# GLA diagonal and finest-level score sums moved to column-tiled fp32 matmuls, with read-ahead in the background fills and a split final output

A Trainium2 kernel in Tile, reviewed for correctness before it was run.

## The reference

~~~python
import jax, jax.numpy as jnp
from jax import lax
import numpy as np
D_MODEL = 2048
BATCH = 1
SEQ = 1024
DEPTH = 1
PLE_DIM = 256
D_MIX = D_MODEL
D_GLA = D_MIX // 2
D_SB = D_MIX - D_GLA
GLA_HEADS = 4
GLA_DK = (D_GLA // 2) // GLA_HEADS
GLA_DV = D_GLA // GLA_HEADS
GLA_GATE_RANK = 16
GLA_TAU = 16.0
GLA_CHUNK = 64
SB_HEADS = 8
SB_DH = D_SB // SB_HEADS
SB_BLOCK = 128
EPS = 1e-6
GLA_QK = GLA_HEADS * GLA_DK
SPLITS = [GLA_QK, GLA_QK, D_GLA, D_GLA, GLA_GATE_RANK, D_SB, D_SB, D_SB, D_SB]
D_IN = sum(SPLITS)
kernel_name = "hybrid_gla_stickbreaking_parallel_heads"
def rmsnorm(x, g):
    xf = x.astype(jnp.float32)
    return xf * lax.rsqrt(jnp.mean(xf * xf, axis=-1, keepdims=True) + EPS) * g.astype(jnp.float32)
def gla_chunked(q, k, v, log_a):
    B, S, H, dk = q.shape
    dv = v.shape[-1]
    C = GLA_CHUNK
    n = S // C
    def to_chunks(t):
        return t.astype(jnp.float32).reshape(B, n, C, H, t.shape[-1]).transpose(1, 0, 3, 2, 4)
    qc = to_chunks(q) * (dk ** -0.5)
    kc = to_chunks(k)
    vc = to_chunks(v)
    bc = jnp.cumsum(to_chunks(log_a), axis=3)
    causal = jnp.tril(jnp.ones((C, C), dtype=bool))[None, None, :, :, None]
    def step(state, inp):
        qi, ki, vi, bi = inp
        inter = jnp.einsum('bhcd,bhde->bhce', qi * jnp.exp(bi), state)
        diff = bi[:, :, :, None, :] - bi[:, :, None, :, :]
        decay = jnp.exp(jnp.where(causal, diff, -jnp.inf))
        scores = jnp.einsum('bhid,bhjd,bhijd->bhij', qi, ki, decay)
        intra = jnp.einsum('bhij,bhje->bhie', scores, vi)
        b_last = bi[:, :, -1:, :]
        new_state = state * jnp.exp(b_last)[:, :, 0, :, None] + jnp.einsum(
            'bhcd,bhce->bhde', ki * jnp.exp(b_last - bi), vi)
        return new_state, inter + intra
    s0 = jnp.zeros((B, H, dk, dv), jnp.float32)
    _, out = lax.scan(step, s0, (qc, kc, vc, bc))
    return out.transpose(1, 0, 3, 2, 4).reshape(B, S, H, dv)
def stick_breaking(q, k, v):
    S = q.shape[2]
    scale = q.shape[-1] ** -0.5
    qf, kf, vf = (t.astype(jnp.float32) for t in (q, k, v))
    outs = []
    for blk in range(S // SB_BLOCK):
        t0 = blk * SB_BLOCK
        t1 = t0 + SB_BLOCK
        z = jnp.einsum('bhtd,bhsd->bhts', qf[:, :, t0:t1], kf[:, :, :t1]) * scale
        t_idx = jnp.arange(t0, t1)[:, None]
        s_idx = jnp.arange(t1)[None, :]
        before = s_idx < t_idx
        log_keep = jnp.where(before, jax.nn.log_sigmoid(-z), 0.0)
        suffix = lax.cumsum(log_keep, axis=3, reverse=True) - log_keep
        w = jnp.where(before, jnp.exp(jax.nn.log_sigmoid(z) + suffix), 0.0)
        outs.append(jnp.einsum('bhts,bhsd->bhtd', w, vf[:, :, :t1]))
    return jnp.concatenate(outs, axis=2)
def setup_inputs(seed: int = 0) -> dict:
    key = jax.random.key(seed)
    ks = jax.random.split(key, 12)
    f32 = jnp.float32
    x = jax.random.normal(ks[0], (BATCH, SEQ, D_MODEL), f32)
    p = jax.random.normal(ks[1], (DEPTH, BATCH, SEQ, PLE_DIM), f32)
    g_pre = 1.0 + 0.02 * jax.random.normal(ks[2], (DEPTH, D_MODEL), f32)
    w_in = jax.random.normal(ks[3], (DEPTH, D_MODEL, D_IN), f32) * D_MODEL ** -0.5
    w_a2 = jax.random.normal(ks[4], (DEPTH, GLA_GATE_RANK, GLA_QK), f32) * GLA_GATE_RANK ** -0.5
    b_a = 0.1 * jax.random.normal(ks[5], (DEPTH, GLA_QK), f32)
    g_gla_head = 1.0 + 0.02 * jax.random.normal(ks[6], (DEPTH, GLA_DV), f32)
    w_out = jax.random.normal(ks[7], (DEPTH, D_MIX, D_MODEL), f32) * D_MIX ** -0.5
    g_post = 1.0 + 0.02 * jax.random.normal(ks[8], (DEPTH, D_MODEL), f32)
    w_ple_gate = jax.random.normal(ks[9], (DEPTH, D_MODEL, D_MODEL), f32) * D_MODEL ** -0.5
    b_ple_gate = 0.02 * jax.random.normal(ks[10], (DEPTH, D_MODEL), f32)
    w_ple_proj = jax.random.normal(ks[11], (DEPTH, PLE_DIM, D_MODEL), f32) * PLE_DIM ** -0.5
    return {"x": x, "p": p, "g_pre": g_pre, "w_in": w_in, "w_a2": w_a2, "b_a": b_a,
            "g_gla_head": g_gla_head, "w_out": w_out, "g_post": g_post,
            "w_ple_gate": w_ple_gate, "b_ple_gate": b_ple_gate, "w_ple_proj": w_ple_proj}
def reference(x, p, g_pre, w_in, w_a2, b_a, g_gla_head, w_out, g_post,
              w_ple_gate, b_ple_gate, w_ple_proj):
    B, S, _ = x.shape
    out_dtype = x.dtype
    h_res = x.astype(jnp.float32)
    offsets = np.cumsum(SPLITS)[:-1].tolist()
    for i in range(DEPTH):
        h = rmsnorm(h_res, g_pre[i])
        u = h @ w_in[i].astype(jnp.float32)
        (gq, gk, gv, g_gate, g_lr, sq, sk, sv, s_gate) = jnp.split(u, offsets, axis=-1)
        log_a = jax.nn.log_sigmoid(g_lr @ w_a2[i].astype(jnp.float32) + b_a[i]) / GLA_TAU
        o_gla = gla_chunked(gq.reshape(B, S, GLA_HEADS, GLA_DK),
                            gk.reshape(B, S, GLA_HEADS, GLA_DK),
                            gv.reshape(B, S, GLA_HEADS, GLA_DV),
                            log_a.reshape(B, S, GLA_HEADS, GLA_DK))
        o_gla = rmsnorm(o_gla, g_gla_head[i]).reshape(B, S, D_GLA) * jax.nn.silu(g_gate)
        def heads(t):
            return t.reshape(B, S, SB_HEADS, SB_DH).transpose(0, 2, 1, 3)
        o_sb = stick_breaking(heads(sq), heads(sk), heads(sv))
        o_sb = o_sb.transpose(0, 2, 1, 3).reshape(B, S, D_SB) * jax.nn.silu(s_gate)
        mix = jnp.concatenate([o_gla, o_sb], axis=-1) @ w_out[i].astype(jnp.float32)
        h_res = h_res + rmsnorm(mix, g_post[i])
        gate = jax.nn.sigmoid(h_res @ w_ple_gate[i].astype(jnp.float32) + b_ple_gate[i])
        h_res = h_res + gate * (p[i].astype(jnp.float32) @ w_ple_proj[i].astype(jnp.float32))
    return h_res.astype(out_dtype)
_drawn_inputs = setup_inputs
def setup_inputs(seed=0):
    import zlib
    import numpy as np
    out = dict(_drawn_inputs(seed))
    spreads = {}
    factors = {}
    for name, (base, spread) in spreads.items():
        noise = np.random.default_rng([zlib.crc32(name.encode()), seed]).standard_normal(out[name].shape)
        drawn = base * np.exp(spread * noise) if base else spread * noise
        out[name] = __import__('jax').numpy.asarray(drawn.astype(out[name].dtype))
    for name, factor in factors.items():
        out[name] = (out[name] * factor).astype(out[name].dtype)
    return out
~~~

## The kernel before

This version passed the check below.

Parts that the change does not touch are left out, as marked.

~~~python
from collections import deque
import functools
import heapq
import itertools
import numpy as np
import concourse.bass as bass
from concourse import mybir
from concourse._compat import with_exitstack
F32 = mybir.dt.float32
F32R = mybir.dt.float32r
U8 = mybir.dt.uint8
U16 = mybir.dt.uint16
QT = 256
AF = mybir.ActivationFunctionType
ALU = mybir.AluOpType
P = 128
D = 2048
T = 1024
HT = 512
KT = D // P
HALVES = (0, 1)
GLA_HEADS = 4
SB_HEADS = 8
DK = 128
TAU = 16.0
EPS = 1e-6
PLE = 256
LEVELS = (64, 32, 16, 8, 4, 2, 1)
OFF_GQ, OFF_GK, OFF_GV, OFF_GG, OFF_LR = 0, 512, 1024, 2048, 3072
OFF_SQ, OFF_SK, OFF_SV, OFF_SG = 3088, 4112, 5136, 6160
def unit_offsets():
    offs = []
    for h in range(GLA_HEADS):
        offs += [OFF_GK + P * h, OFF_GQ + P * h, OFF_GV + 2 * P * h, OFF_GV + 2 * P * h + P]
    for h in range(SB_HEADS):
        offs += [OFF_SK + P * h, OFF_SQ + P * h, OFF_SV + P * h]
    return offs
RATE_GLA = 1.0
W0, W1, WT = 3, 7, (1, 3, 2, 2, 2, 2, 3, 0)
RATE_SB = 0.9
W3 = 4
V_MID, V_END, VW = ("X", "X"), ("E", "E"), 3
L1, L2, PERIOD = 8, 8, 5
W = 2 * HT
KP = KT // 2
LAG = 10
RATE_BG = 0.5
RATE_TAIL = 1.1
LAST_11 = 4
PACE_QKV, PACE_TAIL = 15, 4
@with_exitstack
def layer(ctx, tc, xT, w_in, w_gate, w_lr, w_a2, b_a, g_pre, g_head, w_out, g_post,
          w_g, b_g, w_p, pT, ident, masks, sel_in, out):
    nc = tc.nc
    V, A, G, PE = nc.vector, nc.scalar, nc.gpsimd, nc.tensor
    dma = nc.sync.dma_start
    dma2 = nc.sync.dma_start
    const = ctx.enter_context(tc.tile_pool(name="const", bufs=1))
    def gap(pool, n):
        pool.tile([P, n // 4], F32, name=f"gap{len(gaps)}")
        gaps.append(n)
    gaps = []
    gap(const, 128)
    act = ctx.enter_context(tc.tile_pool(name="act", bufs=1))
    top = ctx.enter_context(tc.tile_pool(name="top", bufs=1, side="right"))
    gap(top, 224)
    w_open = tc.tile_pool(name="w", bufs=4, side="right")
    wpool = w_open.__enter__()
    dram = ctx.enter_context(tc.tile_pool(name="dram", bufs=1, space=bass.MemoryType.DRAM))
    psum = ctx.enter_context(tc.tile_pool(name="psum", bufs=1, space=bass.MemoryType.PSUM))
# ... lines 71 to 74 left out
    def ps(tag):
        bufs = {"dn": 4, "z": 2, "t": 1, "o": 1}[tag]
        return psum.tile([P, HT], F32, tag=tag, name=nm(tag), bufs=bufs)
    def load_const(ap, dt=F32):
        t = const.tile(list(ap.shape), dt, name=nm("c"))
# ... lines 80 to 86 left out
    gpre_s = const.tile(list(g_pre.shape), F32, name=nm("c"))
    G.dma_start(gpre_s, g_pre)
    gap(const, 192)
    ones_r = const.tile([P, P], F32R, name="ones_r")
    def split(hi, lo, src, eng=None):
        A.activation(hi, src, AF.Copy)
        (eng or V).tensor_tensor(lo, src, f(hi), op=ALU.subtract)
    def raw_tile():
        return wpool.tile([P, HT], F32, tag="raw", name=nm("raw"), bufs=2)
# ... lines 96 to 98 left out
    def wload(src):
        n = src.shape[-1]
        with tc.high_priority(offset=700):
            raw = new_raw[turn_raw[0] % len(new_raw)]()
            turn_raw[0] += 1
            hi = wpool.tile([P, HT], F32R, tag="hi", name=nm("hi"))
            lo = wpool.tile([P, HT], F32R, tag="lo", name=nm("lo"))
# ... lines 106 to 108 left out
    def act_wide(hf, kp):
        return (act.tile([P, W], F32R, tag=f"h{hf}_{kp}", name=nm("ah")),
                act.tile([P, W], F32R, tag=f"l{hf}_{kp}", name=nm("al")))
    def part(t, k):
        return t[:, (k % 2) * HT:(k % 2 + 1) * HT]
    def front(t):
# ... lines 115 to 120 left out
    def times(out, a, b):
        V.tensor_tensor(out, a, b, op=ALU.mult)
    def parts(pairs):
        return [tuple(part(t, i) for t in pair) for pair in pairs for i in range(2)]
    def dense(wsrc, acts, halves, evac):
# ... lines 126 to 144 left out
    pace = [0, PACE_QKV]
    def advance(queue):
        while queue:
            if next(queue[0], None) is not None:
                return True
            queue.popleft()
        return False
    def step():
        advance(urgent)
        pace[0] += 1
# ... lines 155 to 157 left out
        while rate[0] >= 1.0:
            rate[0] -= 1.0
            advance(jobs)
    def column_sums(z, src, hi, lo):
        split(hi, lo, src)
        mm(z, ones_r, hi, True, False)
# ... lines 164 to 175 left out
    def new_rstd(hf):
        return const.tile([P, HT], F32, tag=f"rstd{hf}", name=nm("rstd"))
# ... lines 178 to 185 left out
    with tc.tile_pool(name="start", bufs=1) as sp:
        ones = sp.tile([P, P], F32, name="ones")
# ... lines 188 to 192 left out
        lr_raw = sp.tile([P, KT, 16], F32, name="lr_raw")
        lr_w = sp.tile([P, KT, 32], F32, name="lr_w")
# ... lines 195 to 197 left out
        def square(hf, k, raw):
# ... lines 199 to 202 left out
            sq = sp.tile([P, HT], F32, tag=f"sq{hf}", name=nm("sq"), bufs=2)
# ... lines 204 to 211 left out
        for q in range(4):
            w = [wload(w_in[n, q]) for n in range(2)]
            for kk in range(4):
                k = 4 * q + kk
                for hf in HALVES:
                    raw = sp.tile([P, HT], F32, tag="xraw", name=nm("xraw"), bufs=20)
# ... lines 218 to 249 left out
    o_d = [[dram.tile([P, W], F32, name=f"o_d{kp}_{hf}") for kp in range(KP)] for hf in HALVES]
    og_d = [[dram.tile([P, W], F32, name=f"og_d{n}_{hf}") for n in range(KP)] for hf in HALVES]
    keep = ctx.enter_context(tc.tile_pool(name="keep", bufs=1, reuse_waits="tile"))
    with tc.tile_pool(name="att", bufs=1, reuse_waits="tile") as ap:
        BUFS = {"u": 12, "E": 2, "X": 2, "s": 2, "q": 1, "v": 1, "b": 1, "st": 2, "o": 1, "eb": 4}
        GLA_BUFS = {"a2": 1, "a2c": 2, "sg": 1, "lr": 1, "kt": 1, "o2": 1, "mask": 1}
        SB_BUFS = {"E2": 2, "s2": 2, "X2": 1}
        own = [tc.tile_pool(name="gla", bufs=1, reuse_waits="tile")]
        own.append(own[0].__enter__())
        def to_sb():
            own[0].__exit__(None, None, None)
            own[0] = tc.tile_pool(name="sb", bufs=1, reuse_waits="tile")
            own[1] = own[0].__enter__()
        def at(tag, shape=(P, HT), dt=F32):
            pool, bufs = (ap, BUFS[tag]) if tag in BUFS else (own[1], {**GLA_BUFS, **SB_BUFS}[tag])
            return pool.tile(list(shape), dt, tag=tag, name=nm(tag), bufs=bufs)
# ... lines 266 to 274 left out
        pick = const.tile([P, 4], F32, name="pick")
        gap(const, 224)
        V.tensor_copy(pick, sel[:, P:P + 4])
        def evac_plain(dst, scale=None, paired=True):
            def scaled(out, a, b):
                V.scalar_tensor_tensor(out, a, scale, b, op0=ALU.mult, op1=ALU.mult)
# ... lines 281 to 287 left out
            return go
        def evac_turned(dst, parts):
            def go(hf, p):
                vt = at("v")
# ... lines 292 to 298 left out
            return go
        def turn_by_dma(src, n, mid, tag):
            pl = at(mid, (P, 2 * n), U16)
            A.activation(pl.rearrange("p (two n) -> p two n", two=2),
# ... lines 303 to 305 left out
            return tt.rearrange("p (two c t) -> p two c t", two=2, t=P)
        def turn(vt, dst, parts):
            w = turn_by_dma(vt, HT, V_MID[parts - 1], V_END[parts - 1])
            for _ in range(VW):
# ... lines 310 to 314 left out
            yield 1
        def view(t, start, *dims):
            return bass.AP(t.tensor, t.offset + start, [t.ap[0]] + [list(d) for d in dims])
        def keys(t, hl):
# ... lines 319 to 338 left out
        def gla(h, kp, qp, vp):
# ... lines 340 to 345 left out
            for hf in HALVES:
# ... lines 347 to 363 left out
                A.activation(qe, b, AF.Exp, scale=1.0 / TAU)
                if not eb_gap:
                    eb_gap.append(gap(ap, 128))
                eb = at("eb", (P, 4))
                V.tensor_copy(eb.rearrange("p (s c) -> p s c", s=2), view(qe, P - 1, (P + 1, 2), (P, 2)))
                ke = at("E")
                V.tensor_tensor(four(ke), view(b, P - 1, (P + 1, 2), (P, 2), (0, P)), four(b), op=ALU.subtract)
                A.activation(ke, ke, AF.Exp, scale=1.0 / TAU)
                V.tensor_tensor(ke, ke, k, op=ALU.mult)
                G.tensor_tensor(qe, qe, q, op=ALU.mult)
                for _ in range(W0):
                    yield 1
                def factors(hl):
                    ref = view(b, hl - 1, (QT + 1, 2), (2 * hl, P // hl), (0, hl))
                    e = at("E")
                    V.tensor_tensor(keys(e, hl), ref, keys(b, hl), op=ALU.subtract)
                    V.tensor_tensor(queries(e, hl), queries(b, hl), ref, op=ALU.subtract)
                    A.activation(e, e, AF.Exp, scale=1.0 / TAU)
                    x = at("X")
                    times(view(x, 0, (hl, 2), (2 * hl, P // hl), (1, hl)), keys(e, hl), keys(k, hl))
                    times(x[:, QT:].rearrange("p (s n h) -> p s n h", s=2, h=hl), queries(e, hl), queries(q, hl))
                    return x
                def put(li, z):
                    hl = LEVELS[li]
                    m = mask_s[:, QT * li:QT * (li + 1)]
                    V.copy_predicated(queries(sc, hl), *(t.rearrange("p (s n h) -> p s n h", s=2, h=hl)
                                                         for t in (m, z[:, :QT])))
                def level(li, x):
                    z = ps("z")
                    to, moving = (t.rearrange("p (s j m) -> p s j m", s=2, j=2) for t in (z[:, :QT], x[:, QT:]))
                    for j in range(2):
                        mm(to[:, :, j], ch(x, j), moving[:, :, j], True, True)
                    put(li, z)
                def sums(src):
                    n = src.shape[-1]
                    hi, lo = at("X", dt=F32R), at("E", dt=F32R)
                    split(hi[:, :n], lo[:, :n], src)
                    return hi[:, :n], lo[:, :n]
                def add_up(hi, lo):
                    n = hi.shape[-1]
                    z = ps("z")
                    mm(z[:, :n], ones_r, hi, True, False)
                    mm(z[:, :n], ones_r, lo, False, True)
                    return z
                def prep_diag():
                    e = at("E")
                    V.tensor_tensor(e, k, q, op=ALU.mult)
                    return sums(e)
                def put_diag(x):
                    c4 = "p (c t) -> p c t"
                    V.copy_predicated(sc.rearrange(c4, c=4),
                                      mask_s[:, 7 * QT:7 * QT + P].rearrange(c4, c=1).to_broadcast([P, 4, P]),
                                      add_up(*x).rearrange(c4, c=4))
                def prep_one():
                    e = at("E", (P, QT))
                    e4 = e.rearrange("p (s n h) -> p s n h", s=2, h=1)
                    V.tensor_tensor(e4, queries(b, 1), keys(b, 1), op=ALU.subtract)
                    A.activation(e, e, AF.Exp, scale=1.0 / TAU)
                    times(e4, e4, keys(k, 1))
                    times(e4, e4, queries(q, 1))
                    return sums(e)
                terms = [(prep_diag, put_diag)]
                for li in range(6):
                    terms.append((functools.partial(factors, LEVELS[li]), functools.partial(level, li)))
                terms.append((prep_one, lambda x: put(6, add_up(*x))))
                def turn_keys():
                    tp = ps("t")
                    for c in range(4):
                        PE.transpose(ch(tp, c), ch(ke, c), idn)
                    ket = at("kt")
                    A.activation(ket, tp, AF.Copy)
                    return ket
                def states(chunks):
                    ds = ps("t")
                    todo = [c for c in chunks if (hf, c) != (1, 2)]
                    for i, c in enumerate(todo):
                        for dv in range(2):
                            mm(ch(ds, 2 * i + dv), ch(ket, c), ch(vp[dv][hf], c), True, True)
                    for i, c in enumerate(todo):
                        S, d = at(next(state_tags), (P, 256)), ds[:, 256 * i:256 * i + 256]
                        if Ss[-1] is None:
                            A.activation(S, d, AF.Copy)
                        else:
                            V.scalar_tensor_tensor(S, Ss[-1], eb[:, c:c + 1], d, op0=ALU.mult, op1=ALU.add)
                        Ss.append(S)
                xs = [terms[0][0]()]
                for _ in range(W1):
                    yield 1
                for i in range(len(terms)):
                    if i + 1 < len(terms):
                        xs.append(terms[i + 1][0]())
                    for _ in range(WT[i]):
                        yield 1
                    if i == 0:
                        ket = turn_keys()
                    terms[i][1](xs[i])
                    if i == 4:
                        states((0, 1))
                yield 1
                ot = (at("o"), at("o2"))
                for pr in range(2):
                    op = ps("o").rearrange("p (v t) -> p v t", v=2)
                    for c in ((0, 1), (3, 2))[pr]:
                        S = Ss.pop(0)
                        for dv in range(2):
                            reg = ch(op[:, dv], c % 2)
                            mm(reg, ch(vp[dv][hf], c), ch(sc, c), True, S is None)
                            if S is not None:
                                mm(reg, ch(S, dv), ch(qe, c), False, True)
                    if pr == 0:
                        states((3, 2))
                    for dv in range(2):
                        A.activation((back if pr else front)(ot[dv]), op[:, dv], AF.Copy)
                    for _ in range(2 - pr):
                        yield 1
# ... lines 479 to 488 left out
                tags = iter("XEXEX")
                rsqrt_mean(sq, 256, r, lambda dt=F32: at(next(tags), dt=dt))
                for dv in range(2):
                    V.scalar_tensor_tensor(ot[dv], ot[dv], ghead_s[:, dv:dv + 1], r,
                                           op0=ALU.mult, op1=ALU.mult)
                    dma2(part(o_d[hf][h], dv), ot[dv])
        def sb():
            scale = float(P) ** -0.5
# ... lines 497 to 510 left out
            for h in range(SB_HEADS):
# ... lines 512 to 528 left out
                def scores(hf, qi, c0):
                    S = (4 * hf + qi + 1) * P
# ... lines 531 to 557 left out
                    return turn_by_dma(sg, n, "X2", tag), n
                def turned(out, g, parts):
                    wt = at("v")
                    to = wt.bitcast(U16).rearrange("p (i j t two) -> p two i j t", i=2, j=2, two=2)
# ... lines 562 to 569 left out
                    out.extend((wh, wl, n))
                def values(h, vp, accum, item, g, last, w):
                    hf, pr, c0 = item
                    if hf not in accum:
# ... lines 574 to 629 left out
        sx_d = {n: [dram.tile([P, W], F32, name=f"{n}x_d{i}") for i in range(4)] for n in ("S1", "S2", "S3", "S4")}
# ... lines 631 to 687 left out
        u1_d = dram.tile([P, W], F32, name="u1_d")
        c11_d = [dram.tile([P, W], F32, name=f"c11_d{i}") for i in range(4)]
        g_sets = {"S1": [], "S2": []}
        def x_set(name, hf):
            def load(k):
                t = at("u")
                dma2(t, part(sx_d[name][k // 2], k))
# ... lines 695 to 697 left out
            for k in range(8):
# ... lines 699 to 705 left out
                yield 1
        def small_product(a, src, evac):
            p = ps("dn")
            for q in range(2):
                hi, lo = wload(part(src, q))
                for kk in range(4):
                    k = 4 * q + kk
                    sl = slice(kk * P, (kk + 1) * P)
                    ah, al = a[k]
                    mm(p, hi[:, sl], ah, k == 0, False)
                    mm(p, lo[:, sl], ah, False, False)
                    mm(p, hi[:, sl], al, False, k == 7)
                    if k % 2:
                        step()
            with tc.high_priority(offset=300):
                evac(p)
        u1_s = {}
        def keep_u1(j):
            def go(p):
                if j < 6:
                    if j % 2 == 0:
                        u1_s[j // 2] = keep.tile([P, W], F32, tag="ar", name=nm("ar"), bufs=3)
                    A.activation(part(u1_s[j // 2], j), p, AF.Copy)
                    return
                u1_s[j] = at("u")
                A.activation(u1_s[j], p, AF.Copy)
                dma2(part(u1_d, j), u1_s[j])
            return go
        def keep_11(j, new):
            def go(p):
                t = new()
                V.tensor_tensor(t, p, part(u1_s[j // 2], j) if j < 6 else u1_s[j], op=ALU.add)
                dma2(part(c11_d[j // 2], j), t)
            return go
        while beside:
            advance(beside)
        rate[1], pace[1] = RATE_TAIL, PACE_TAIL
        beside.append(x_set("S2", 1))
        for j in range(8):
            small_product(x_act[0][:8], w_gate[0, 0, j], keep_u1(j))
        while beside:
            advance(beside)
        beside.append(x_set("S1", 0))
        pace[1] = 2
        order_11 = (6, 7, 0, 1, 2, 3, 4, 5)
        for j in order_11[:8 - LAST_11]:
            small_product(x_act[0][8:], w_gate[1, 0, j], keep_11(j, lambda: at("u")))
        while urgent or jobs or beside:
            advance(beside)
            advance(urgent) or advance(jobs)
        own[0].__exit__(None, None, None)
    mp = ctx.enter_context(tc.tile_pool(name="mix", bufs=1, reuse_waits="tile"))
    late = [None]
    def mt(tag, bufs, n=W, dt=F32, name=None):
        pool = keep if tag == "ar" else mp if tag in ("wr", "wh", "wl", "cw") else late[0]
        return pool.tile([P, n], dt, tag=tag, name=nm(name or tag), bufs=bufs)
    cw = {}
    def at_cw(j):
        if j % 2 == 0:
            cw[0] = mt("cw", 1)
        return part(cw[0], j)
    for j in order_11[8 - LAST_11:]:
        small_product(x_act[0][8:], w_gate[1, 0, j], keep_11(j, lambda: at_cw(j)))
    w_open.__exit__(None, None, None)
    late[0] = ctx.enter_context(tc.tile_pool(name="late", bufs=1, reuse_waits="tile", side="right"))
    if True:
        slots = [[(1, kp) for kp in range(4, 8)], [(1, kp) for kp in range(4)], [(0, kp) for kp in range(4)]]
        def drams(name, n):
            return [dram.tile([P, W], F32, name=f"{name}{i}") for i in range(n)]
        def state(which):
            return [act.tile([P, W], F32, tag=f"{which}0_{kp}", name=nm("st")) for kp in range(4, 8)]
        def to_slot(s, i, raw):
            pair = act_wide(*slots[s][i])
            split(*pair, raw)
            return pair
        spare = itertools.cycle((("ar", 3), ("ar", 3), ("ar", 3), ("cw", 1)))
        def staged(src):
            t = mt(*next(spare))
            dma2(t, src)
            return t
        def job(gen):
            jobs.append(gen)
        def drain():
            while jobs:
                advance(jobs)
        def add(dst, a, b):
            V.tensor_tensor(dst, a, b, op=ALU.add)
        def sub(dst, a, b):
            V.tensor_tensor(dst, a, b, op=ALU.subtract)
        def wload2(src):
            raw = mt("wr", 5)
            dma(raw, src)
            return raw
        def wsplit(raw):
            hi, lo = mt("wh", 3, dt=F32R), mt("wl", 3, dt=F32R)
            split(hi, lo, raw)
            return hi, lo
        ahead = functools.partial(tc.high_priority, offset=700)
        soon = functools.partial(tc.high_priority, offset=300)
        def product(a, w, mid=None, at=4):
            p = ps("dn")
            hi, lo = w
            for k in range(8):
                sl = slice(k * P, (k + 1) * P)
                ah, al = a[k]
                mm(p, hi[:, sl], ah, k == 0, False)
                mm(p, lo[:, sl], ah, False, False)
                mm(p, hi[:, sl], al, False, k == 7)
                if mid and k == at:
                    mid()
                step()
            return p
        st_u, st_v = state("h"), state("l")
        def u(j):
            return part(st_u[j // 2], j)
        def v(j):
            return part(st_v[j // 2], j)
        sets = {}
        def fill(name, slot, make):
            pairs = []
            for i in range(4):
                raw = make(i)
                yield 1
                pairs.append(to_slot(slot, i, raw))
                yield 1
            sets[name], sets[name + " pairs"] = parts(pairs), pairs
        def plain(src):
            return lambda i: staged(src[i])
        def both(a, b, op):
            def make(i):
                x, y = staged(a[i]), staged(b[i])
                op(x, x, y)
                return x
            return make
        def sums_12():
            s1, s2 = [], []
            for i in range(4):
                a, b = staged(og_d[1][i]), staged(og_d[1][i + 4])
                add(a, a, b)
                hi, lo = sets["A11 pairs"][i]
                add(b, f(hi), f(lo))
                sub(b, b, a)
                dma2(s2_d[i], b)
                yield 1
                s2.append(to_slot(1, i, b))
                yield 1
                s1.append(to_slot(2, i, a))
                yield 1
            sets["S1"], sets["S2"] = parts(s1), parts(s2)
        rate[1] = RATE_BG
        m_d, s2_d, t2_d, t3_d = drams("m_d", 4), drams("s2_d", 4), drams("t2_d", 8), drams("t3_d", 8)
        c_d = [drams(f"c{hf}_d", KP) for hf in HALVES]
        h_d = [drams(f"h{hf}_d", KP) for hf in HALVES]
        squared = {}
        def squares(hf, c):
            if hf not in squared:
                squared[hf] = mt("acc", 1)
                A.activation(squared[hf], c, AF.Square)
                return
            sq = mt("sq", 1)
            A.activation(sq, c, AF.Square)
            add(squared[hf], sq, squared[hf])
        r = {}
        def norm(hf):
            with tc.high_priority(offset=600):
                r[hf] = new_rstd(hf)
                s0, s1 = part(squared[hf], 0), part(squared[hf], 1)
                add(s0, s0, s1)
                hl = mt("sq", 1, dt=F32R)
                z = ps("z")
                column_sums(z, s0, part(hl, 0), part(hl, 1))
                V.tensor_scalar(s1, z, 1.0 / D, EPS, op0=ALU.mult, op1=ALU.add)
                A.activation(s0, s1, AF.Ln)
# ... lines 879 to 883 left out
                V.tensor_tensor(t, s0, t, op=ALU.mult)
        def stream(hf, kp, c):
            x = staged(xT[hf, kp])
            for n in (2 * kp, 2 * kp + 1):
# ... lines 888 to 892 left out
        wide = {}
        def gate(n, hf, p, other):
            key = n // 8, hf
            if n % 2 == 0:
# ... lines 897 to 902 left out
            finish(z, hf, n // 2)
        def finish(z, hf, kp):
            o, g = staged(o_d[hf][kp]), mt("sq", 1)
            z3 = z.rearrange("p (a t) -> p a t", a=2)
# ... lines 907 to 934 left out
        job(fill("S4", 2, plain(sx_d["S4"])))
        job(gates_11())
        for j in range(8):
            with ahead():
# ... lines 939 to 945 left out
        for j in range(8):
            with ahead():
                w = wsplit(wload2(t3_d[j]))
            p = product(sets["S3"], w)
            gate(j, 1, p, u(j))
            gate(8 + j, 1, p, v(j))
        drain()
        job(fill("A11", 0, plain(og_d[0])))
        for j in range(8):
            with ahead():
                w = wsplit(wload2(w_gate[1, 1, j]))
            p = product(sets["S4"], w)
            gate(8 + j, 0, p, v(j))
        drain()
        st_u, st_v = state("h"), state("l")
        job(sums_12())
        for j in range(8):
            with ahead():
                w = wsplit(wload2(w_out[0, 0, j]))
            p = product(sets["A11"], w)
            with soon():
                A.activation(u(j), p, AF.Copy)
                if j % 2:
                    A.dma_start(m_d[j // 2], st_u[j // 2])
        drain()
        job(fill("S3", 0, both(og_d[1], og_d[0], sub)))
        for j in range(8):
            with ahead():
                b11, t1, t2 = (wload2(w_out[kh, nh, j]) for kh, nh in ((0, 0), (0, 1), (1, 1)))
                sub(t1, t1, b11)
                sub(t2, t1, t2)
                w2, w1 = wsplit(t2), wsplit(t1)
                add(b11, b11, t2)
                dma2(t2_d[j], t2)
                dma2(t3_d[j], b11)
            p = product(sets["S2"], w2)
            with soon():
                add(u(j), p, u(j))
            p = product(sets["S1"], w1)
            with soon():
                add(v(j), p, u(j))
        drain()
        job(fill("A22", 1, plain(og_d[1][4:])))
        job(fill("A12", 2, plain(og_d[0][4:])))
        for j in range(8):
            with ahead():
                w = wsplit(wload2(t3_d[j]))
            p = product(sets["S3"], w)
            with soon():
                if j % 2 == 0:
                    c = mt("ev", 3)
                add(part(c, j), p, v(j))
                add(u(j), p, u(j))
                if j % 2:
                    dma2(c_d[1][4 + j // 2], c)
                    squares(1, c)
        drain()
        job(fill("S4", 0, both(og_d[0][4:], s2_d, add)))
        for j in range(8):
            with ahead():
                t4, t2 = wload2(w_out[1, 0, j]), wload2(t2_d[j])
                add(t4, t4, t2)
                w = wsplit(t4)
            p = product(sets["A22"], w)
            with soon():
                add(u(j), p, u(j))
                if j % 2:
                    squares(1, st_u[j // 2])
        drain()
        def stream_1(half, slot):
            pairs = []
            for i in range(4):
                c = staged(c_d[1][4 + i]) if half else st_u[i]
                yield from stream(1, 4 * half + i, c)
                pairs.append(to_slot(slot, i, c))
                yield 1
            sets[half] = parts(pairs)
        norm(1)
        job(stream_1(0, 1))
        for j in range(8):
            with ahead():
                w = wsplit(wload2(w_out[1, 0, j]))
            p = product(sets["A12"], w)
            with soon():
                if j % 2 == 0:
                    c = staged(m_d[j // 2])
                add(part(c, j), p, part(c, j))
                if j % 2:
                    dma2(c_d[0][j // 2], c)
                    squares(0, c)
        drain()
        job(stream_1(1, 2))
        for j in range(8):
            with ahead():
# ... lines 1040 to 1047 left out
        def load_p(hf):
            raw = staged(pT[hf])
            hi, lo = mt("sq", 1, dt=F32R, name="ph"), mt("acc", 1, dt=F32R, name="pl")
            split(hi, lo, raw)
            p_act[hf] = parts([(hi, lo)])
        turns = [(j, 1) for j in range(16)] + [(n, 0) for j in range(8) for n in (8 + j, j)]
        w_ready = {}
        def prepare(i):
            if i < len(turns) and turns[i] not in w_ready:
                with ahead():
                    wr, wh, wl = mt("pr", 2, 256), mt("ph", 2, 256, F32R), mt("pl", 2, 256, F32R)
                    dma2(wr, w_p[turns[i][0]])
                    split(wh, wl, wr)
                w_ready[turns[i]] = wh, wl
        def embed(n, hf):
            def go():
                if hf not in p_act:
                    load_p(hf)
                i = turns.index((n, hf))
                prepare(i)
                prepare(i + 1)
                wh, wl = w_ready[n, hf]
                z = ps(next(pw_tags))
                for k in range(2):
                    sl = slice(k * P, (k + 1) * P)
                    ah, al = p_act[hf][k]
                    mm(z, wh[:, sl], ah, k == 0, False)
                    mm(z, wl[:, sl], ah, False, False)
                    mm(z, wh[:, sl], al, False, k == 1)
                pw[n, hf] = z
                prepare(i + 2)
            return go
        def gated(n, hf, p, other, last=False):
            key = n // 8, hf
            if n % 2 == 0:
                wide[key] = mt("ev", 3)
                res[key] = staged(h_d[hf][n // 2])
            t, h = part(wide[key], n), res[key]
            add(t, p, other)
            g = mt("g", 1, HT)
            A.activation(g, t, AF.Sigmoid, bias=bg_s[:, n:n + 1])
            V.tensor_tensor(t, pw.pop((n, hf)), g, op=ALU.mult)
            if last:
                add(t, t, part(h, n))
                dma2(part(out[hf, n // 2], n), t)
            elif n % 2:
                add(wide[key], wide[key], h)
                dma2(out[hf, n // 2], wide[key])
        def stream_0():
            norm(0)
            load_p(1)
            s2 = []
            for i in range(4):
                c = staged(c_d[0][i])
                yield from stream(0, i, c)
                yield from stream(0, i + 4, st_v[i])
                a = staged(h_d[1][i])
                add(st_v[i], st_v[i], c)
                sub(a, a, st_v[i])
                yield 1
                s2.append(to_slot(0, i, a))
                yield 1
            sets["S2"], sets["pairs2"] = parts(s2), s2
        job(stream_0())
        for j in range(8):
            with ahead():
# ... lines 1114 to 1117 left out
        drain()
        job(fill("S1", 1, lambda i: st_v[i]))
        for j in range(8):
            with ahead():
                w = wsplit(wload2(w_g[1, 0, j]))
            p = product(sets[1], w, embed(j, 1))
            with soon():
                gated(j, 1, p, u(j))
        drain()
        def make_4(i):
            a = staged(h_d[1][4 + i])
            for t in sets["pairs2"][i]:
                add(a, a, f(t))
            return a
        t2_d = drams("u2_d", 8)
        st_v = state("l")
        job(fill("S4", 2, make_4))
        for j in range(8):
            with ahead():
                b11, t1, t2 = (wload2(w_g[kh, nh, j]) for kh, nh in ((0, 0), (0, 1), (1, 1)))
                sub(t1, t1, b11)
                sub(t2, t1, t2)
                w2, w1 = wsplit(t2), wsplit(t1)
                dma2(t2_d[j], t2)
            p = product(sets["S2"], w2)
            with soon():
                add(u(j), p, u(j))
            p = product(sets["S1"], w1)
            with soon():
                add(v(j), p, u(j))
        drain()
        job(fill("S3", 0, both(h_d[0], h_d[1], sub)))
        job(fill("A22", 1, plain(h_d[0][4:])))
        for j in range(8):
            with ahead():
                w = wsplit(wload2(w_g[1, 1, j]))
            p = product(sets["S4"], w, embed(8 + j, 1))
            with soon():
                gated(8 + j, 1, p, v(j))
        drain()
        for j in range(8):
            with ahead():
                t2, t3, t4 = wload2(t2_d[j]), wload2(w_g[0, 0, j]), wload2(w_g[1, 0, j])
                add(t3, t3, t2)
                add(t4, t4, t2)
                w3, w4 = wsplit(t3), wsplit(t4)
            p = product(sets["S3"], w3, embed(8 + j, 0), at=6 if j == 0 else 4)
            with soon():
                gated(8 + j, 0, p, v(j))
                add(u(j), p, u(j))
            p = product(sets["A22"], w4, embed(j, 0))
            with soon():
                gated(j, 0, p, u(j), last=j >= 6)
def units(w):
    n = w.shape[1] // P
    w = w.reshape(4, 4, P, n, P)
    return np.ascontiguousarray(w.transpose(3, 0, 2, 1, 4)).reshape(n, 4, P, 4 * P)
def quarters(w):
    w = w.reshape(2, 8, P, 2, 8, P)
    return np.ascontiguousarray(w.transpose(0, 3, 4, 2, 1, 5)).reshape(2, 2, 8, P, 8 * P)
def columns(v):
    return np.ascontiguousarray(v.reshape(-1, P).T)
def kernel(x, p, g_pre, w_in, w_a2, b_a, g_gla_head, w_out, g_post, w_ple_gate, b_ple_gate,
# ... lines 1181 to 1186 left out
    def tokens(a):
        k = a.shape[1] // P
        return c(a.T.reshape(k // 2, 2, P, 2, HT).transpose(3, 0, 2, 1, 4)).reshape(2, k // 2, P, W)
    w = np.asarray(w_in)[0]
    wi = np.concatenate([w[:, o:o + P] for o in unit_offsets()], axis=1)
# ... lines 1192 to 1195 left out
    lvl = np.zeros((P, 8, 2, 2, 64), np.uint8)
    lvl[:, 7].reshape(P, QT)[:, :P] = eye
    for li, hl in enumerate(LEVELS):
        m = (j[:, None] // (2 * hl) == j // (2 * hl)) & (j[:, None] % (2 * hl) < hl) & (j % (2 * hl) >= hl)
        hi = (j % (2 * hl) >= hl).nonzero()[0]
        lvl[:, li, 0] = m[:, None, hi]
        lvl[:, li, 1] = m[::-1, None, hi[::-1]]
    ins = {
        "xT": tokens(np.asarray(x)[0]),
# ... lines 1205 to 1224 left out
    args = {n: nc.dram_tensor(n, a.shape, mybir.dt.from_np(a.dtype), kind="ExternalInput").ap()
            for n, a in ins.items()}
    out = nc.dram_tensor("out", (2, KP, P, W), F32, kind="ExternalOutput").ap()
# ... lines 1228 to 1234 left out
~~~

## The change

The change replaces the hi/lo all-ones matmuls for the diagonal and the finest GLA level with four 32-column fp32 matmuls. Each one computes only the 32-row block that the mask can select, which saves PE time and one split per term. The background fills now issue the next load before consuming the current one, and the S1 gate set is loaded in wide tiles after the attention pools close. The last output tile is finished in two halves on two DMA queues to shorten the tail.

~~~diff
--- before.py
+++ after.py
@@ -35,9 +35,9 @@
     for h in range(SB_HEADS):
         offs += [OFF_SK + P * h, OFF_SQ + P * h, OFF_SV + P * h]
     return offs
 RATE_GLA = 1.0
-W0, W1, WT = 3, 7, (1, 3, 2, 2, 2, 2, 3, 0)
+W0, W1, W2, W4 = 3, 8, (2, 2, 2, 2, 2, 3), 2
 RATE_SB = 0.9
 W3 = 4
 V_MID, V_END, VW = ("X", "X"), ("E", "E"), 3
 L1, L2, PERIOD = 8, 8, 5
@@ -393,40 +393,36 @@
                     to, moving = (t.rearrange("p (s j m) -> p s j m", s=2, j=2) for t in (z[:, :QT], x[:, QT:]))
                     for j in range(2):
                         mm(to[:, :, j], ch(x, j), moving[:, :, j], True, True)
                     put(li, z)
-                def sums(src):
-                    n = src.shape[-1]
-                    hi, lo = at("X", dt=F32R), at("E", dt=F32R)
-                    split(hi[:, :n], lo[:, :n], src)
-                    return hi[:, :n], lo[:, :n]
-                def add_up(hi, lo):
-                    n = hi.shape[-1]
-                    z = ps("z")
-                    mm(z[:, :n], ones_r, hi, True, False)
-                    mm(z[:, :n], ones_r, lo, False, True)
-                    return z
+                def by_rows(z, e, *dims):
+                    step = dims[-1][0] * dims[-1][1]
+                    for g in range(4):
+                        PE.matmul(view(z[32 * g:32 * g + 32], step * g, *dims), f(ones_r)[:, :32],
+                                  view(e, step * g, *dims), start=True, stop=True, tile_position=(0, 32 * g))
                 def prep_diag():
                     e = at("E")
                     V.tensor_tensor(e, k, q, op=ALU.mult)
-                    return sums(e)
-                def put_diag(x):
+                    return e
+                def put_diag(e):
                     c4 = "p (c t) -> p c t"
+                    z = ps("z")
+                    by_rows(z, e, (P, 4), (1, 32))
                     V.copy_predicated(sc.rearrange(c4, c=4),
                                       mask_s[:, 7 * QT:7 * QT + P].rearrange(c4, c=1).to_broadcast([P, 4, P]),
-                                      add_up(*x).rearrange(c4, c=4))
+                                      z.rearrange(c4, c=4))
                 def prep_one():
                     e = at("E", (P, QT))
                     e4 = e.rearrange("p (s n h) -> p s n h", s=2, h=1)
                     V.tensor_tensor(e4, queries(b, 1), keys(b, 1), op=ALU.subtract)
                     A.activation(e, e, AF.Exp, scale=1.0 / TAU)
                     times(e4, e4, keys(k, 1))
                     times(e4, e4, queries(q, 1))
-                    return sums(e)
-                terms = [(prep_diag, put_diag)]
-                for li in range(6):
-                    terms.append((functools.partial(factors, LEVELS[li]), functools.partial(level, li)))
-                terms.append((prep_one, lambda x: put(6, add_up(*x))))
+                    return e
+                def put_one(e):
+                    z = ps("z")
+                    by_rows(z, e, (64, 4), (1, 16))
+                    put(6, z)
                 def turn_keys():
                     tp = ps("t")
                     for c in range(4):
                         PE.transpose(ch(tp, c), ch(ke, c), idn)
@@ -445,22 +441,24 @@
                             A.activation(S, d, AF.Copy)
                         else:
                             V.scalar_tensor_tensor(S, Ss[-1], eb[:, c:c + 1], d, op0=ALU.mult, op1=ALU.add)
                         Ss.append(S)
-                xs = [terms[0][0]()]
+                diag, xs = prep_diag(), factors(LEVELS[0])
                 for _ in range(W1):
                     yield 1
-                for i in range(len(terms)):
-                    if i + 1 < len(terms):
-                        xs.append(terms[i + 1][0]())
-                    for _ in range(WT[i]):
+                for i in range(6):
+                    x, xs = xs, factors(LEVELS[i + 1]) if i < 5 else prep_one()
+                    for _ in range(W2[i]):
                         yield 1
                     if i == 0:
                         ket = turn_keys()
-                    terms[i][1](xs[i])
-                    if i == 4:
+                        put_diag(diag)
+                    level(i, x)
+                    if i == 3:
                         states((0, 1))
-                yield 1
+                put_one(xs)
+                for _ in range(W4):
+                    yield 1
                 ot = (at("o"), at("o2"))
                 for pr in range(2):
                     op = ps("o").rearrange("p (v t) -> p v t", v=2)
                     for c in ((0, 1), (3, 2))[pr]:
@@ -744,10 +742,8 @@
         for j in range(8):
             small_product(x_act[0][:8], w_gate[0, 0, j], keep_u1(j))
         while beside:
             advance(beside)
-        beside.append(x_set("S1", 0))
-        pace[1] = 2
         order_11 = (6, 7, 0, 1, 2, 3, 4, 5)
         for j in order_11[:8 - LAST_11]:
             small_product(x_act[0][8:], w_gate[1, 0, j], keep_11(j, lambda: at("u")))
         while urgent or jobs or beside:
@@ -763,10 +759,28 @@
     def at_cw(j):
         if j % 2 == 0:
             cw[0] = mt("cw", 1)
         return part(cw[0], j)
+    def x_set_wide(name, hf):
+        def load(kp):
+            t = mt("wr", 5)
+            dma2(t, sx_d[name][kp])
+            return t
+        ready = load(0)
+        yield 1
+        for kp in range(4):
+            now, ready = ready, load(kp + 1) if kp < 3 else None
+            yield 1
+            wides = act_wide(hf, kp)
+            split(*wides, now)
+            g_sets[name] += parts([wides])
+            yield 1
+    beside.append(x_set_wide("S1", 0))
+    pace[1] = 1
     for j in order_11[8 - LAST_11:]:
         small_product(x_act[0][8:], w_gate[1, 0, j], keep_11(j, lambda: at_cw(j)))
+    while beside:
+        advance(beside)
     w_open.__exit__(None, None, None)
     late[0] = ctx.enter_context(tc.tile_pool(name="late", bufs=1, reuse_waits="tile", side="right"))
     if True:
         slots = [[(1, kp) for kp in range(4, 8)], [(1, kp) for kp in range(4)], [(0, kp) for kp in range(4)]]
@@ -820,28 +834,35 @@
             return part(st_u[j // 2], j)
         def v(j):
             return part(st_v[j // 2], j)
         sets = {}
-        def fill(name, slot, make):
+        def fill(name, slot, load, join=None):
             pairs = []
+            ready = load(0)
+            yield 1
             for i in range(4):
-                raw = make(i)
-                yield 1
-                pairs.append(to_slot(slot, i, raw))
+                now, ready = ready, load(i + 1) if i < 3 else None
+                yield 1
+                if join:
+                    now = join(*now)
+                    yield 1
+                pairs.append(to_slot(slot, i, now))
                 yield 1
             sets[name], sets[name + " pairs"] = parts(pairs), pairs
         def plain(src):
             return lambda i: staged(src[i])
         def both(a, b, op):
-            def make(i):
-                x, y = staged(a[i]), staged(b[i])
+            def join(x, y):
                 op(x, x, y)
                 return x
-            return make
+            return lambda i: (staged(a[i]), staged(b[i])), join
         def sums_12():
             s1, s2 = [], []
+            ready = staged(og_d[1][0]), staged(og_d[1][4])
+            yield 1
             for i in range(4):
-                a, b = staged(og_d[1][i]), staged(og_d[1][i + 4])
+                (a, b), ready = ready, i < 3 and (staged(og_d[1][i + 1]), staged(og_d[1][i + 5]))
+                yield 1
                 add(a, a, b)
                 hi, lo = sets["A11 pairs"][i]
                 add(b, f(hi), f(lo))
                 sub(b, b, a)
@@ -967,9 +988,9 @@
                 A.activation(u(j), p, AF.Copy)
                 if j % 2:
                     A.dma_start(m_d[j // 2], st_u[j // 2])
         drain()
-        job(fill("S3", 0, both(og_d[1], og_d[0], sub)))
+        job(fill("S3", 0, *both(og_d[1], og_d[0], sub)))
         for j in range(8):
             with ahead():
                 b11, t1, t2 = (wload2(w_out[kh, nh, j]) for kh, nh in ((0, 0), (0, 1), (1, 1)))
                 sub(t1, t1, b11)
@@ -999,9 +1020,9 @@
                 if j % 2:
                     dma2(c_d[1][4 + j // 2], c)
                     squares(1, c)
         drain()
-        job(fill("S4", 0, both(og_d[0][4:], s2_d, add)))
+        job(fill("S4", 0, *both(og_d[0][4:], s2_d, add)))
         for j in range(8):
             with ahead():
                 t4, t2 = wload2(w_out[1, 0, j]), wload2(t2_d[j])
                 add(t4, t4, t2)
@@ -1082,16 +1103,20 @@
             if n % 2 == 0:
                 wide[key] = mt("ev", 3)
                 res[key] = staged(h_d[hf][n // 2])
             t, h = part(wide[key], n), res[key]
-            add(t, p, other)
             g = mt("g", 1, HT)
-            A.activation(g, t, AF.Sigmoid, bias=bg_s[:, n:n + 1])
-            V.tensor_tensor(t, pw.pop((n, hf)), g, op=ALU.mult)
-            if last:
-                add(t, t, part(h, n))
-                dma2(part(out[hf, n // 2], n), t)
-            elif n % 2:
+            e = pw.pop((n, hf))
+            pieces = [slice(i * QT, (i + 1) * QT) for i in range(2)] if last == 2 else [slice(0, HT)]
+            for c in pieces:
+                add(t[:, c], p[:, c], other[:, c])
+                A.activation(g[:, c], t[:, c], AF.Sigmoid, bias=bg_s[:, n:n + 1])
+            for i, c in enumerate(pieces):
+                V.tensor_tensor(t[:, c], e[:, c], g[:, c], op=ALU.mult)
+                if last:
+                    add(t[:, c], t[:, c], part(h, n)[:, c])
+                    (A.dma_start if i else dma2)(part(out[hf, n // 2], n)[:, c], t[:, c])
+            if n % 2 and not last:
                 add(wide[key], wide[key], h)
                 dma2(out[hf, n // 2], wide[key])
         def stream_0():
             norm(0)
@@ -1124,15 +1149,16 @@
             with soon():
                 gated(j, 1, p, u(j))
         drain()
         def make_4(i):
-            a = staged(h_d[1][4 + i])
+            return staged(h_d[1][4 + i]), i
+        def join_4(a, i):
             for t in sets["pairs2"][i]:
                 add(a, a, f(t))
             return a
         t2_d = drams("u2_d", 8)
         st_v = state("l")
-        job(fill("S4", 2, make_4))
+        job(fill("S4", 2, make_4, join_4))
         for j in range(8):
             with ahead():
                 b11, t1, t2 = (wload2(w_g[kh, nh, j]) for kh, nh in ((0, 0), (0, 1), (1, 1)))
                 sub(t1, t1, b11)
@@ -1145,9 +1171,9 @@
             p = product(sets["S1"], w1)
             with soon():
                 add(v(j), p, u(j))
         drain()
-        job(fill("S3", 0, both(h_d[0], h_d[1], sub)))
+        job(fill("S3", 0, *both(h_d[0], h_d[1], sub)))
         job(fill("A22", 1, plain(h_d[0][4:])))
         for j in range(8):
             with ahead():
                 w = wsplit(wload2(w_g[1, 1, j]))
@@ -1166,9 +1192,9 @@
                 gated(8 + j, 0, p, v(j))
                 add(u(j), p, u(j))
             p = product(sets["A22"], w4, embed(j, 0))
             with soon():
-                gated(j, 0, p, u(j), last=j >= 6)
+                gated(j, 0, p, u(j), last=max(j - 5, 0))
 def units(w):
     n = w.shape[1] // P
     w = w.reshape(4, 4, P, n, P)
     return np.ascontiguousarray(w.transpose(3, 0, 2, 1, 4)).reshape(n, 4, P, 4 * P)
~~~

## The check

The check is the build for the chip, then a run in the instruction-level simulator with its race detector on. The run must end, and the outputs must be finite and agree with the reference within bounds. The ways it can end:

A. it passes
B. a data race: two accesses to the same memory (SBUF, PSUM or DRAM) that nothing orders, a PSUM bank conflict among them
C. a semaphore race: a wait that different increments can meet, or an increment or clear that is not ordered with a wait and can change what the wait sees
D. deadlock or hang: instructions wait on each other for ever, whether the build finds the cycle, the simulator stops, or the run times out
E. NaN or inf turns up in an output or on the way
F. wrong values: finite, but they differ from the reference by more than the check allows
G. a read of memory that was never written or still holds another tile's data, or an access out of bounds
H. the build refuses the kernel: no space, an operand or instruction that the hardware rules do not allow, or a check of the builder such as low-precision accumulation
I. the chip stops the program with an error

## The review, before the run

**Column-tiled sums.** `by_rows(z, e, (P, 4), (1, 32))` has step 32. Group g writes partitions 32g..32g+31 and columns 128c+32g..+31, which is where the identity mask has its ones.

For `(64, 4), (1, 16)` the step is 16. At hl=1 the mask selects partition 2i, or 2i+1 in the mirrored half, at column i. Partitions 32g..32g+31 therefore pair with columns 16g..16g+15, and every selected element is written in both halves.

`f(ones_r)[:, :32]` has K=128 and M=32, and output start partition 32g matches `tile_position=(0, 32 * g)`. Each `start=True` clears only its own bank and quadrant, as the Trainium skill's "PSUM — Partial Sum Buffer" page says, so the four groups do not disturb each other. Plain fp32 is at least as accurate as the old split.

**Least trusted place.** `put_diag` hands all of `z.rearrange(c4, c=4)` to `copy_predicated`, but only a quarter of z was written. `put(6, z)` does the same with `z[:, :QT]`. The remaining bytes hold an earlier z tile's data.

The mask discards all of them, so no value or NaN can reach `sc`. A check that judges the whole data operand would still refuse the read. No line closes this; it rests on predicated-off elements not counting. Slot release and the RAW edges on the four matmuls order the accesses, so there is no race.

**Slots E and X (2 each).** `ke` and the diagonal `e` both stay live when `factors(LEVELS[0])` asks for a third E. They are released by `turn_keys` and `by_rows`, which need only t or z slots and no later E or X. The old code already needed this look-ahead, because `lo` was a third E beside `ke` and `e`. X use falls: level(i) frees its X before the factors two levels on need it.

**Loop.** `x, xs = xs, factors(...) if i < 5 else prep_one()` binds as intended. Levels 0..5 each get their own x, and `put_one` gets the last e. W2 has six entries. `states((0, 1))` still follows level 3.

**Read-ahead.** `both` keeps at most two pairs live, four tiles, against ar×3 + cw×1 in a cycle of four. `join(x_i, y_i)` depends on no later load, so slots free in order.

With `gated` holding one `res` tile across two products, the order is x0,y0,x1,y1,r0,x2,y2,x3,y3. Whichever of these falls on cw, each release depends only on tiles already placed. `sums_12` also holds four, and its main loop stages none. `make_4` returns `(tile, i)`, which matches `join_4(a, i)`. All calls of `both` are now starred.

**x_set_wide.** It uses `wr` with the same five buffers as `wload2`, from the already open `mp`. It overwrites h0_0..3 and l0_0..3, whose last readers were the products on `x_act[0][:8]`; the loop running now reads `x_act[0][8:]`. `while beside` finishes it before `w_open` closes. `wr` now overlaps the w pool in time, but the visible w tags come to about 20 KiB and the later `late` pool is larger, so space should hold. `u1_s[6]` and `u1_s[7]` are consumed before the att pool closes, since `order_11` puts them first.

**Final output.** `last` is 1 for j=6 and 2 for j=7. The two 256-column pieces are disjoint in t, g, p, e and `out`, so the sync and ACT DMAs do not overlap. `if n % 2 and not last` keeps the paired store for the other tiles. `pw.pop` happens once.

**Semaphores.** All of them are generated by Tile, and no manual count changes.

The masked read of z is the main open point. Arithmetic, ordering and slot counts otherwise close.

A 0.56, B 0.02, C 0.01, D 0.05, E 0.02, F 0.03, G 0.25, H 0.05, I 0.01

Forecast: A

## The result

The version read memory that it had not written, or went out of bounds.

~~~text
RuntimeError: Attempt to read data for psum tensor z_248_1305 (id: 22) accessed memory that's potentially conflicting with
  - z_184_939 (line 77, id: 15)
~~~

## The repair

A later version passed the same check. Against the failing version:

~~~diff
--- before.py
+++ after.py
@@ -388,46 +388,48 @@
                     m = mask_s[:, QT * li:QT * (li + 1)]
                     V.copy_predicated(queries(sc, hl), *(t.rearrange("p (s n h) -> p s n h", s=2, h=hl)
                                                          for t in (m, z[:, :QT])))
                 def level(li, x):
                     z = ps("z")
                     to, moving = (t.rearrange("p (s j m) -> p s j m", s=2, j=2) for t in (z[:, :QT], x[:, QT:]))
                     for j in range(2):
                         mm(to[:, :, j], ch(x, j), moving[:, :, j], True, True)
                     put(li, z)
-                def by_rows(z, e, *dims):
-                    step = dims[-1][0] * dims[-1][1]
-                    for g in range(4):
-                        PE.matmul(view(z[32 * g:32 * g + 32], step * g, *dims), f(ones_r)[:, :32],
-                                  view(e, step * g, *dims), start=True, stop=True, tile_position=(0, 32 * g))
+                def by_rows(e, n, m):
+                    z = ps("z")
+                    rows = [slice(32 * g, 32 * g + 32) for g in range(4)]
+                    for g, r in enumerate(rows):
+                        PE.matmul(z[r, :4 * n].rearrange("p (c t) -> p c t", c=4), f(ones_r)[:, :32],
+                                  view(e, n * g, (m, 4), (1, n)), start=True, stop=True,
+                                  tile_position=(0, 32 * g))
+                    return [(r, z[r, :4 * n]) for r in rows]
                 def prep_diag():
                     e = at("E")
                     V.tensor_tensor(e, k, q, op=ALU.mult)
                     return e
                 def put_diag(e):
-                    c4 = "p (c t) -> p c t"
-                    z = ps("z")
-                    by_rows(z, e, (P, 4), (1, 32))
-                    V.copy_predicated(sc.rearrange(c4, c=4),
-                                      mask_s[:, 7 * QT:7 * QT + P].rearrange(c4, c=1).to_broadcast([P, 4, P]),
-                                      z.rearrange(c4, c=4))
+                    for g, (r, z) in enumerate(by_rows(e, 32, P)):
+                        m = mask_s[r, 7 * QT + 32 * g:7 * QT + 32 * g + 32].rearrange("p (c t) -> p c t", c=1)
+                        V.copy_predicated(view(sc[r], 32 * g, (P, 4), (1, 32)), m.to_broadcast([32, 4, 32]),
+                                          z.rearrange("p (c t) -> p c t", c=4))
                 def prep_one():
                     e = at("E", (P, QT))
                     e4 = e.rearrange("p (s n h) -> p s n h", s=2, h=1)
                     V.tensor_tensor(e4, queries(b, 1), keys(b, 1), op=ALU.subtract)
                     A.activation(e, e, AF.Exp, scale=1.0 / TAU)
                     times(e4, e4, keys(k, 1))
                     times(e4, e4, queries(q, 1))
                     return e
                 def put_one(e):
-                    z = ps("z")
-                    by_rows(z, e, (64, 4), (1, 16))
-                    put(6, z)
+                    for g, (r, z) in enumerate(by_rows(e, 16, 64)):
+                        V.copy_predicated(view(sc[r], 32 * g + 1, (QT - 1, 2), (P, 2), (2, 16)),
+                                          view(mask_s[r], 6 * QT + 16 * g, (P, 2), (64, 2), (1, 16)),
+                                          z.rearrange("p (s c t) -> p s c t", s=2, c=2))
                 def turn_keys():
                     tp = ps("t")
                     for c in range(4):
                         PE.transpose(ch(tp, c), ch(ke, c), idn)
                     ket = at("kt")
                     A.activation(ket, tp, AF.Copy)
                     return ket
                 def states(chunks):
                     ds = ps("t")
~~~

## Why

**The fault.** In the failing version `by_rows` writes only part of a z tile, and the instruction that follows reads much more of it.

In `put_diag` the call is `by_rows(z, e, (P, 4), (1, 32))`. Group g writes partitions 32g to 32g+31, at four runs of 32 columns that start at 32g, 128+32g, 256+32g and 384+32g. That is 128 of 512 columns on each partition, or 16384 of 65536 elements.

`V.copy_predicated` then takes `z.rearrange(c4, c=4)` as its data, which is all 128 partitions and all 512 columns. On partition 0, for instance, column 32 is read and no matmul of this tile wrote it.

`put_one` repeats the pattern. `by_rows(z, e, (64, 4), (1, 16))` writes 64 columns per partition, while `put(6, z)` reads `z[:, :QT]`, which is 256 columns. Again three quarters of the read is unwritten.

**How the message comes about.** `ps("z")` gives z tiles two slots of one tag. The new tile takes a slot that an earlier z tile used. The four matmuls make a quarter of the bytes read its own, and the others still belong to the earlier occupant.

The message says that a read through `z_248_1305` touched memory that potentially conflicts with `z_184_939`, created at line 77. Counting from the excerpt, line 77 is `return psum.tile([P, HT], F32, tag=tag, name=nm(tag), bufs=bufs)`. The mask does not enter into it: the operand names the bytes, so they count as read.

The version before did not do this. `add_up` put `ones_r`, with 128 columns, against all n columns, so `put_diag` and `put` read fully written regions. `level` still writes both j halves of `z[:, :QT]`.

**The repair.** `by_rows` now allocates z and writes `z[r, :4 * n]` densely for each group. It returns exactly those pieces in `return [(r, z[r, :4 * n]) for r in rows]`.

`put_diag` and `put_one` each become four `V.copy_predicated` calls, one per 32-row group. Each takes only its own piece as data: 128 columns in the first case and 64 in the second, all written. The views of `sc` and `mask_s` are narrowed to the same block.

For `put_one` the `sc` view starts at 32g+1, and its second half at 32g+256. That matches the odd queries of the first half and the even queries of the mirrored half.

This removes the read of foreign bytes; it does not hide it behind a memset or an exemption. The values selected into `sc` are meant to be the same in both versions. Packing the columns densely is probably a convenience, since strided reads of the written runs would also avoid foreign bytes (not run). No line of the repair touches the read-ahead, `x_set_wide` or the split output, so none of these is needed to explain the message.

**What is not settled.** The message does not name the reading instruction. `put_diag` precedes `put_one` in each pass and both write `sc` on the Vector engine, so a `put_diag` read is the likely first one. Which earlier product filled `z_184_939` is not shown. Repairing only one of the two calls was not run.

## On a chip

Probably only the checker objects. By the code, the mask drops every element outside the written blocks, and the version before already relied on that mask to keep unwanted sums out of `sc`; Tile's slot release orders the earlier tile's accesses before the new matmuls. No chip run is shown.

## The review in hindsight

The review named the cause and chose another letter. It wrote that "only a quarter of z was written" and that "The remaining bytes hold an earlier z tile's data", then let the forecast rest on "predicated-off elements not counting", although it said itself that "No line closes this".

The support for that assumption could have been checked in the code before any run. In the version before, `add_up` wrote all of the columns that `put_diag` and `put` read, and `level` fills both j halves of `z[:, :QT]`. So no earlier `copy_predicated` on a z tile in the lines shown had data partly outside its own tile's writes, and there the earlier pass gave no support for an exemption. The operand `z.rearrange(c4, c=4)` names 65536 elements against 16384 written.

The argument that no stale value reaches `sc` concerns the result. It is a reason against wrong values or NaN in `sc`, and does not make the read legal. The block arithmetic for `by_rows` and the order on the slot were right.

## What to carry to other kernels

When a change makes a producer write fewer bytes of a tile, recount every consumer's operand against the bytes written, per partition and per column. A predicate or mask that discards the surplus does not shrink the operand: here the read was refused although the mask would drop those elements. Narrow the data, mask and destination together to the written blocks, even if it takes several instructions. An earlier pass with the same consumer proves nothing about such a read if the producer used to fill the whole region.
